# Routing lists: choosing the order in which the middle experts take their turns in the mixture loop

A Trainium2 kernel in raw Bass, reviewed for correctness before it was run.

## The reference

~~~python
import jax, jax.numpy as jnp
from jax import lax
import numpy as np
D_MODEL = 1024
BATCH = 1
SEQ = 512
DEPTH = 1
CONV_CH = D_MODEL
CONV_WIDTH = 31
HEAD_DIM = 64
N_Q_HEADS = D_MODEL // HEAD_DIM
N_KV_HEADS = N_Q_HEADS // 8
GROUP = N_Q_HEADS // N_KV_HEADS
WINDOW = 128
ROT_DIM = HEAD_DIM // 4
ROPE_THETA = 500000.0
W_CONV_COLS = 2 * CONV_CH
W_Q_COLS = N_Q_HEADS * HEAD_DIM
W_KV_COLS = N_KV_HEADS * HEAD_DIM
W_GATE_COLS = 2 * D_MODEL
IN_COLS = W_CONV_COLS + W_Q_COLS + 2 * W_KV_COLS + W_GATE_COLS
N_EXPERTS = 32
TOP_K = 4
D_EXPERT = D_MODEL
SWIGLU_LIMIT = 7.0
SWIGLU_ALPHA = 1.702
EXPERT_BLOCK = 128
RMS_EPS = 1e-5
LN_EPS = 1e-5
kernel_name = "hybrid_conformer_swa_sink_moe_block"
F32 = jnp.float32
def rms_norm(x, g):
    xf = x.astype(F32)
    y = xf * lax.rsqrt(jnp.mean(xf * xf, axis=-1, keepdims=True) + RMS_EPS)
    return (y * g.astype(F32)).astype(x.dtype)
def layer_norm(x, g, b):
    xf = x.astype(F32)
    mu = jnp.mean(xf, axis=-1, keepdims=True)
    var = jnp.mean(jnp.square(xf - mu), axis=-1, keepdims=True)
    y = (xf - mu) * lax.rsqrt(var + LN_EPS)
    return (y * g.astype(F32) + b.astype(F32)).astype(x.dtype)
def partial_rotary(x, positions):
    inv_freq = ROPE_THETA ** (-jnp.arange(0, ROT_DIM, 2, dtype=F32) / ROT_DIM)
    ang = positions.astype(F32)[..., None] * inv_freq
    cos = jnp.cos(ang)[:, :, None, :]
    sin = jnp.sin(ang)[:, :, None, :]
    xr = x[..., :ROT_DIM].astype(F32)
    x1, x2 = xr[..., : ROT_DIM // 2], xr[..., ROT_DIM // 2:]
    rot = jnp.concatenate([x1 * cos - x2 * sin, x2 * cos + x1 * sin], axis=-1)
    return jnp.concatenate([rot.astype(x.dtype), x[..., ROT_DIM:]], axis=-1)
def conformer_conv_branch(a, w_dw, b_dw, g_ln, b_ln, w_proj):
    val, gate = jnp.split(a, 2, axis=-1)
    c = val * jax.nn.sigmoid(gate)
    c = lax.conv_general_dilated(
        c, w_dw[:, None, :], window_strides=(1,),
        padding=[(CONV_WIDTH - 1, 0)],
        dimension_numbers=("NWC", "WIO", "NWC"),
        feature_group_count=CONV_CH) + b_dw
    c = layer_norm(c, g_ln, b_ln)
    c = jax.nn.silu(c)
    return c @ w_proj
def sliding_window_sink_attention(q, k, v, sinks):
    B, S = q.shape[0], q.shape[1]
    nb = S // WINDOW
    qb = q.reshape(B, nb, WINDOW, N_KV_HEADS, GROUP, HEAD_DIM)
    kb = k.reshape(B, nb, WINDOW, N_KV_HEADS, HEAD_DIM)
    vb = v.reshape(B, nb, WINDOW, N_KV_HEADS, HEAD_DIM)
    pad = jnp.zeros_like(kb[:, :1])
    kk = jnp.concatenate([jnp.concatenate([pad, kb[:, :-1]], axis=1), kb], axis=2)
    vv = jnp.concatenate([jnp.concatenate([pad, vb[:, :-1]], axis=1), vb], axis=2)
    scale = HEAD_DIM ** -0.5
    s = jnp.einsum("bnqhgd,bnkhd->bnhgqk", qb, kk, preferred_element_type=F32) * scale
    q_idx = jnp.arange(WINDOW)[:, None] + WINDOW
    k_idx = jnp.arange(2 * WINDOW)[None, :]
    rel = q_idx - k_idx
    band = (rel >= 0) & (rel < WINDOW)
    first = (jnp.arange(nb)[:, None, None] > 0) | (k_idx[None] >= WINDOW)
    mask = band[None] & first
    s = jnp.where(mask[None, :, None, None], s, -jnp.inf)
    sink = jnp.broadcast_to(sinks.astype(F32).reshape(1, 1, N_KV_HEADS, GROUP, 1, 1),
                            s.shape[:-1] + (1,))
    p = jax.nn.softmax(jnp.concatenate([s, sink], axis=-1), axis=-1)[..., :-1]
    o = jnp.einsum("bnhgqk,bnkhd->bnqhgd", p.astype(vv.dtype), vv)
    return o.reshape(B, S, N_Q_HEADS * HEAD_DIM)
def moe_ffn(u, w_router, b_router, w_mlp1, b_mlp1, w_mlp2, b_mlp2):
    B, S, D = u.shape
    t = u.reshape(-1, D)
    T = t.shape[0]
    n_assign = T * TOP_K
    logits = (t @ w_router + b_router).astype(F32)
    top_val, top_idx = lax.top_k(logits, TOP_K)
    gate = jax.nn.softmax(top_val, axis=-1)
    flat_e = top_idx.reshape(-1)
    flat_tok = jnp.arange(n_assign, dtype=jnp.int32) // TOP_K
    flat_g = gate.reshape(-1)
    order = jnp.argsort(flat_e)
    se = flat_e[order]
    counts = jnp.bincount(flat_e, length=N_EXPERTS)
    padded = (counts + EXPERT_BLOCK - 1) // EXPERT_BLOCK * EXPERT_BLOCK
    starts = jnp.cumsum(counts) - counts
    pstarts = jnp.cumsum(padded) - padded
    dest = pstarts[se] + jnp.arange(n_assign) - starts[se]
    n_blk = (n_assign + EXPERT_BLOCK - 1) // EXPERT_BLOCK + N_EXPERTS
    n_rows = n_blk * EXPERT_BLOCK
    row_tok = jnp.zeros((n_rows,), jnp.int32).at[dest].set(flat_tok[order])
    row_gate = jnp.zeros((n_rows,), F32).at[dest].set(flat_g[order])
    pends = jnp.cumsum(padded)
    blk_start = jnp.arange(n_blk) * EXPERT_BLOCK
    blk_e = jnp.minimum(jnp.sum(blk_start[:, None] >= pends[None, :], axis=1), N_EXPERTS - 1)
    xs = t[row_tok].reshape(n_blk, EXPERT_BLOCK, D)
    def expert_block(args):
        xb, e = args
        h = xb @ w_mlp1[e] + b_mlp1[e]
        glu, lin = jnp.split(h, 2, axis=-1)
        glu = jnp.minimum(glu, SWIGLU_LIMIT)
        lin = jnp.clip(lin, -SWIGLU_LIMIT, SWIGLU_LIMIT)
        a = glu * jax.nn.sigmoid(SWIGLU_ALPHA * glu) * (lin + 1)
        return a @ w_mlp2[e] + b_mlp2[e]
    ys = lax.map(expert_block, (xs, blk_e)).reshape(n_rows, D)
    out = jnp.zeros((T, D), u.dtype).at[row_tok].add(ys * row_gate[:, None].astype(ys.dtype))
    return out.reshape(B, S, D)
def setup_inputs(seed: int = 0) -> dict:
    key = jax.random.key(seed)
    ks = jax.random.split(key, 20)
    L, D, C, E, F = DEPTH, D_MODEL, CONV_CH, N_EXPERTS, D_EXPERT
    nrm = lambda k, shape, fan: jax.random.normal(k, shape, F32) * (fan ** -0.5)
    x = jax.random.normal(ks[0], (BATCH, SEQ, D), F32)
    positions = jnp.broadcast_to(jnp.arange(SEQ, dtype=jnp.int32), (BATCH, SEQ))
    return {
        "x": x,
        "positions": positions,
        "g_mix_norm": 1.0 + 0.02 * jax.random.normal(ks[1], (L, D), F32),
        "w_in": nrm(ks[2], (L, D, IN_COLS), D),
        "w_dw": nrm(ks[3], (L, CONV_WIDTH, C), CONV_WIDTH),
        "b_dw": 0.01 * jax.random.normal(ks[4], (L, C), F32),
        "g_conv_ln": 1.0 + 0.02 * jax.random.normal(ks[5], (L, C), F32),
        "b_conv_ln": 0.01 * jax.random.normal(ks[6], (L, C), F32),
        "w_conv_out": nrm(ks[7], (L, C, D), C),
        "attn_sinks": 0.5 * jax.random.normal(ks[8], (L, N_Q_HEADS), F32),
        "w_attn_out": nrm(ks[9], (L, N_Q_HEADS * HEAD_DIM, D), N_Q_HEADS * HEAD_DIM),
        "w_out": nrm(ks[10], (L, D, D), D),
        "g_ffn_norm": 1.0 + 0.02 * jax.random.normal(ks[11], (L, D), F32),
        "w_router": nrm(ks[12], (L, D, E), D),
        "b_router": 0.01 * jax.random.normal(ks[13], (L, E), F32),
        "w_mlp1": nrm(ks[14], (L, E, D, 2 * F), D),
        "b_mlp1": 0.01 * jax.random.normal(ks[15], (L, E, 2 * F), F32),
        "w_mlp2": nrm(ks[16], (L, E, F, D), F),
        "b_mlp2": 0.01 * jax.random.normal(ks[17], (L, E, D), F32),
        "g_final": 1.0 + 0.02 * jax.random.normal(ks[18], (D,), F32),
    }
def reference(x, positions, g_mix_norm, w_in, w_dw, b_dw, g_conv_ln, b_conv_ln, w_conv_out,
              attn_sinks, w_attn_out, w_out, g_ffn_norm, w_router, b_router,
              w_mlp1, b_mlp1, w_mlp2, b_mlp2, g_final):
    B, S, D = x.shape
    h = x
    split_at = np.cumsum([W_CONV_COLS, W_Q_COLS, W_KV_COLS, W_KV_COLS]).tolist()
    for l in range(DEPTH):
        u = rms_norm(h, g_mix_norm[l])
        proj = u @ w_in[l]
        a_conv, q, k, v, gates = jnp.split(proj, split_at, axis=-1)
        y_conv = conformer_conv_branch(a_conv, w_dw[l], b_dw[l], g_conv_ln[l],
                                       b_conv_ln[l], w_conv_out[l])
        q = partial_rotary(q.reshape(B, S, N_Q_HEADS, HEAD_DIM), positions)
        k = partial_rotary(k.reshape(B, S, N_KV_HEADS, HEAD_DIM), positions)
        v = v.reshape(B, S, N_KV_HEADS, HEAD_DIM)
        y_attn = sliding_window_sink_attention(q, k, v, attn_sinks[l]) @ w_attn_out[l]
        g_conv, g_attn = jnp.split(jax.nn.sigmoid(gates), 2, axis=-1)
        h = h + (g_conv * y_conv + g_attn * y_attn) @ w_out[l]
        u2 = rms_norm(h, g_ffn_norm[l])
        h = h + moe_ffn(u2, w_router[l], b_router[l], w_mlp1[l], b_mlp1[l],
                        w_mlp2[l], b_mlp2[l])
    return rms_norm(h, g_final)
_drawn_inputs = setup_inputs
def setup_inputs(seed=0):
    import zlib
    import numpy as np
    out = dict(_drawn_inputs(seed))
    spreads = {}
    factors = {'b_conv_ln': 2.803, 'attn_sinks': 5.901, 'b_mlp1': 8.0, 'b_mlp2': 8.0, 'g_final': 2.906}
    for name, (base, spread) in spreads.items():
        noise = np.random.default_rng([zlib.crc32(name.encode()), seed]).standard_normal(out[name].shape)
        drawn = base * np.exp(spread * noise) if base else spread * noise
        out[name] = __import__('jax').numpy.asarray(drawn.astype(out[name].dtype))
    for name, factor in factors.items():
        out[name] = (out[name] * factor).astype(out[name].dtype)
    return out
~~~

## The kernel before

This version passed the check below.

Parts that the change does not touch are left out, as marked.

~~~python
from contextlib import ExitStack
import numpy as np
import concourse.bass as bass
from concourse import mybir
F32 = mybir.dt.float32
F32R = mybir.dt.float32r
BF16 = mybir.dt.bfloat16
I32 = mybir.dt.int32
ALU = mybir.AluOpType
ACT = mybir.ActivationFunctionType
AX = mybir.AxisListType
P = 128
D = 1024
SEQ = 512
TT = SEQ // P
KB = D // P
TAPS = 31
TAPS_V = 25
TAPS_P = TAPS - TAPS_V
HALO = TAPS - 1
CW = SEQ + HALO
HEADS = 16
KV = 2
HD = 64
WIN = 128
SCALE = HD ** -0.5
EPS = 1e-5
E = 32
TOPK = 4
CAP = 96
G = 32
NG = CAP // G
K_EACH = 4
PAIRS = KB // 2
FC = 256
LIMIT = 7.0
ALPHA = 1.702
MORE = (SEQ * TOPK) // CAP
NSLOT = 4
LIST = 3
I_MEAN, I_VAR = 7, 11
NU = 16
C_CONV, C_Q, C_KV, C_GATE, C_COUT, C_AOUT, C_WOUT, N_CHUNK = 0, 16, 24, 28, 44, 52, 60, 68
SKIP = 27
C_LATE = C_COUT - 2
# ... lines 46 to 53 left out
K_ID, K_MEAN, K_ONE, K_ROT, K_MASK = 0, 128, 256, 384, 512
K_FREQ = K_MASK + 512
K_HALFPI = K_FREQ + 1
K_P = K_HALFPI + 1
K_E = K_P + 1
K_TILE = K_E + E
K_SEG = K_TILE + TT
K_W = K_SEG + P
B_TRI, B_ONE, B_SLOT = 0, 128, 256
HOT = NG * P + CAP
B_TOK = B_SLOT + HOT
B_W = B_TOK + TT * 3
V_DW, V_BDW, V_GLN, V_BLN, V_GMIX, V_BR = 0, 248, 256, 264, 272, 280
V_W = 281
TWO_PI = 2.0 * np.pi
PI_A = 6.28125
PI_B = float(np.floor((TWO_PI - PI_A) * 2**20) / 2**20)
PI_C = float(TWO_PI - PI_A - PI_B)
ROUND = 1.5 * 2.0**23
MASKED = -1e30
TAP_AT = {first + x: (block, x) for block, first in enumerate((4, 8, 12, 15, 19, 23, 26, 31)) for x in range(3)}
TAP_AT.update({28: (6, 1), 29: (6, 2)})
del TAP_AT[SKIP]
SUM_AT = {18: (1, 2), 22: (3,), 30: (4, 5), 34: (6,), 35: (7,)}
UNROUTED = 4096.0
NOWHERE = 1024.0
ROWS = SEQ * TOPK
SKIPPED = 4096.0
# ... lines 82 to 110 left out
def dense_half(nc, t):
# ... lines 112 to 114 left out
    with nc.Block() as block:
# ... lines 116 to 150 left out
        def _(pool):
# ... lines 152 to 154 left out
            def weight_rest(slot, hi, count):
                pool.wait_ge(t.s_whi, count)
                pool.tensor_tensor(t.wlo[:, slot, :], t.wring[:, slot, :], hi.bitcast(F32), ALU.subtract).then_inc(t.s_wlo, 1)
            def rest(x, hi, lo, k, count):
                pool.wait_ge(t.s_hi, count)
                pool.tensor_tensor(lo[:, k, :], x[:, k, :], hi[:, k, :].bitcast(F32), ALU.subtract).then_inc(t.s_lo, 1)
            def add_rows(which, rows, k):
                if k > 1:
                    pool.wait_ge(t.s_csum, which * (KB - 1) + k - 1)
                total = t.csum[:, which, :]
                pool.tensor_tensor(total, rows[:, 0, :] if k == 1 else total, rows[:, k, :], ALU.add).then_inc(t.s_csum, 1)
            def add_conv(k):
                pool.wait_ge(t.s_conv, k + 1)
# ... lines 168 to 349 left out
        def _(pe):
# ... lines 351 to 362 left out
            def scores(u):
# ... lines 364 to 370 left out
                for x in range(2):
                    for half in range(2):
                        rows = slice(half * HD, half * HD + HD)
                        mm = pe.matmul(bank[2 * (u % 2) + half][:, x * 2 * WIN:(x + 1) * 2 * WIN], t.qT[rows, hp + x, blk * WIN:(blk + 1) * WIN],
                                       t.kT[rows, kv, blk * WIN:(blk + 2) * WIN], start=True, stop=True)
# ... lines 376 to 390 left out
            for n in range(C_GATE, C_COUT):
# ... lines 392 to 413 left out
                if i >= I_MEAN:
                    for j in range(2 * (i - I_MEAN), min(2 * (i - I_MEAN) + 2, KB + KV)):
                        if j >= 2:
                            pe.wait_ge(t.s_rot, j - 1)
# ... lines 418 to 463 left out
            for k in range(KB):
# ... lines 465 to 467 left out
                for j in range(TT):
                    for c in range(2):
                        tok, col = slice(j * P, (j + 1) * P), slice(c * SEQ, (c + 1) * SEQ)
                        mm = parts(bank[2 * j + c][:, :], t.mix_hi[:, k, tok], t.mix_lo[:, k, tok], upper(t, n)[:, col], t.wlo[:, n % NSLOT, col],
                                   k == 0, k == KB - 1)
# ... lines 473 to 513 left out
            for c in range(LIST):
                mm = pe.matmul(bank[7][0:1, c * P:(c + 1) * P], t.listcol[:, c:c + 1], ident, start=True, stop=True)
            mm.then_inc(t.s_listrow, 1)
            pe.wait_ge(t.s_diag, 1)
            pe.matmul(bank[4][:, 0:P], t.kf[:, K_ONE:K_ONE + P], t.diag[:, :], start=True, stop=True).then_inc(t.s_first, 1)
        @block.vector
        def _(dve):
# ... lines 521 to 533 left out
            step.link(dve.tensor_copy(t.ang[:, :], t.pos_i[:, :]))
            step.link(dve.tensor_scalar(t.ang[:, :], t.ang[:, :], t.kf[:, K_FREQ:K_FREQ + 1], None, ALU.mult))
            step.link(dve.tensor_scalar(t.cos[:, :], t.ang[:, :], 1.0 / TWO_PI, ROUND, ALU.mult, ALU.add))
            step.link(dve.tensor_scalar(t.cos[:, :], t.cos[:, :], ROUND, None, ALU.subtract))
            for part in (PI_A, PI_B, PI_C):
                step.link(dve.scalar_tensor_tensor(t.ang[:, :], t.cos[:, :], -part, t.ang[:, :], ALU.mult, ALU.add))
            step.link(dve.tensor_scalar(t.ang[:, :], t.ang[:, :], 3.1415925, -3.1415925, ALU.min, ALU.max))
            dve.tensor_scalar(t.cos[:, :], t.ang[:, :], -1.0, None, ALU.mult).then_inc(t.s_ang, 1)
            dve.wait_ge(t.s_ang, 1)
            dve.tensor_tensor(t.cos[:, :], t.cos[:, :], t.ang[:, :], ALU.max).then_inc(t.s_ang, 1)
            dve.wait_ge(t.s_zero, 1)
            with dve.Fori(0, KB) as i:
# ... lines 546 to 554 left out
                conv.add(dve.tensor_scalar(even, tap(0), weight(0), t.chan[:, bass.ds(i + V_BDW, 1)], ALU.mult, ALU.add))
                conv.add(dve.tensor_scalar(odd, tap(1), weight(1), None, ALU.mult))
                for k in range(2, TAPS_V):
                    acc = odd if k % 2 else even
# ... lines 559 to 568 left out
            for k in range(KB):
                dve.tensor_tensor(t.cv[:, k, :], t.cv[:, k, :], bank[6][:, :], ALU.subtract).then_inc(t.s_cent, 1)
            dve.wait_ge(t.s_rope, 2)
            dve.wait_ge(t.s_evac, C_KV + KV)
# ... lines 573 to 585 left out
            def masked(u):
# ... lines 587 to 597 left out
                mx, sinks = t.mx[:, u, :], t.sinks[:, 4 * (u // 8 * 2 + u % 2):4 * (u // 8 * 2 + u % 2) + 4]
                step.link(dve.tensor_reduce(mx, t.sm[:, u % 2, :, :], AX.X, ALU.max))
                step.link(dve.scalar_tensor_tensor(mx, mx, SCALE, sinks, ALU.mult, ALU.max))
                step.link(dve.tensor_scalar(t.negm[:, u, :], mx, -1.0, None, ALU.mult))
                dve.tensor_tensor(t.esink[:, u, :], sinks, t.negm[:, u, :], ALU.add).then_inc(t.s_max, 1)
            def output_rest(u):
                dve.wait_ge(t.s_eo, u + 1)
                dve.tensor_tensor(heads_of(t.o_lo, u), halves(bank[6][:, 0:2 * WIN], WIN), heads_of(t.o_hi, u).bitcast(F32), ALU.subtract).then_inc(t.s_olo, 1)
            def gate_conv(k):
                dve.wait_ge(t.s_prod, used(C_COUT + k))
                dve.tensor_tensor(t.mix[:, k, :], bank[7][:, :], t.gates[:, k, :], ALU.mult).then_inc(t.s_merge, 1)
            def probabilities(u):
# ... lines 610 to 612 left out
                for x in range(4):
                    step.add(dve.tensor_scalar(t.sm[:, u % 2, x, :], t.sm[:, u % 2, x, :], t.rsum[:, u, x:x + 1], None, ALU.mult))
                step.sync()
                dve.sem_inc(t.s_prob, 1)
# ... lines 617 to 627 left out
                    dve.wait_ge(t.s_pv, u)
                dve.tensor_copy(t.pT[:, 1, :, :], halves(bank[5][:, :], P)).then_inc(t.s_ept1, 1)
                if u + 2 < NU:
                    masked(u + 2)
                if u + 1 < NU:
                    probabilities(u + 1)
                output_rest(u)
                if u % 2 == 0 and u:
                    gate_conv(u // 2 - 1)
            gate_conv(KB - 1)
            dve.wait_ge(t.s_merge, KB)
            for k in range(KB):
                dve.wait_ge(t.s_prod, used(C_AOUT + k))
                step.link(dve.tensor_tensor(t.odd[:, :], bank[(C_AOUT + k) % NSLOT][:, :], t.gates[:, KB + k, :], ALU.mult))
                dve.tensor_tensor(t.mix[:, k, :], t.mix[:, k, :], t.odd[:, :], ALU.add).then_inc(t.s_merge, 1)
                dve.wait_ge(t.s_merge, KB + k + 1)
            dve.wait_ge(t.s_x, 16)
            def residual(j):
                if j < TT - 1:
                    dve.wait_ge(t.s_rows, j + 1)
                else:
                    dve.wait_ge(t.s_prod, used(N_CHUNK - 1))
                for c in range(2):
                    dve.tensor_tensor(t.h[:, j, c * SEQ:(c + 1) * SEQ], t.h[:, j, c * SEQ:(c + 1) * SEQ], bank[2 * j + c][:, :], ALU.add).then_inc(t.s_h, 1)
            def normed(j):
                dve.wait_ge(t.s_root, 5 + j)
                step.link(dve.reciprocal(t.ss[:, j:j + 1], t.ss[:, j:j + 1]))
                dve.scalar_tensor_tensor(t.u2[:, j, :], t.h[:, j, :], t.ss[:, j:j + 1], t.gffn[:, :], ALU.mult, ALU.mult).then_inc(t.s_u2, 1)
            dve.wait_ge(t.s_late, 48)
            for j in range(TT):
                residual(j)
                if j:
                    dve.wait_ge(t.s_h, 2 * j)
                    normed(j - 1)
            dve.wait_ge(t.s_h, 2 * TT)
            normed(TT - 1)
            for j in range(TT):
                dve.wait_ge(t.s_ut, 2 * j + 2)
                dve.tensor_copy(t.u2T[:, 4:8, j * P:(j + 1) * P], halves(bank[2 * (j % 2) + 1][:, :], P)).then_inc(t.s_eut1, 1)
            dve.wait_ge(t.s_route, 1)
            dve.tensor_scalar(t.lT[:, :], bank[4][:, 0:P], t.chan[:, V_BR:V_BR + 1], None, ALU.add).then_inc(t.s_lt, 1)
            dve.wait_ge(t.s_route, 2)
            step.link(dve.tensor_copy(t.logits[:, :, :], halves(bank[5][:, 0:P], E)))
            for j in range(TT):
                step.add(dve.max(t.top[:, j, :], t.logits[:, j, :]))
            step.sync()
            dve.tensor_scalar(t.nv1[:, :].unsqueeze(2), t.top[:, :, 0:1], -1.0, None, ALU.mult).then_inc(t.s_top, 1)
            v4 = t.top[:, :, TOPK - 1:TOPK].to_broadcast([P, TT, E])
            step.add(dve.tensor_tensor(t.sel[:, :, :], t.logits[:, :, :], v4, ALU.is_gt))
            step.link(dve.tensor_tensor(t.tie[:, :, :], t.logits[:, :, :], v4, ALU.is_equal))
            step.link(dve.tensor_reduce(t.room[:, :], t.sel[:, :, :], AX.X, ALU.add))
            step.link(dve.tensor_scalar(t.room[:, :], t.room[:, :], -1.0, float(TOPK), ALU.mult, ALU.add))
            def running(out, x):
                step.link(dve.tensor_tensor_scan(flat(out), t.kf[:, K_SEG:K_SEG + P], flat(x), 0.0, ALU.mult, ALU.add))
            running(t.rank, t.tie)
            step.link(dve.tensor_tensor(t.rank[:, :, :], t.rank[:, :, :], t.room[:, :].unsqueeze(2).to_broadcast([P, TT, E]), ALU.is_le))
            step.link(dve.tensor_tensor(t.tie[:, :, :], t.tie[:, :, :], t.rank[:, :, :], ALU.mult))
            step.link(dve.tensor_tensor(t.sel[:, :, :], t.sel[:, :, :], t.tie[:, :, :], ALU.add))
            dve.tensor_copy(t.selb[:, :, :], t.sel[:, :, :]).then_inc(t.s_sel, 1)
            dve.wait_ge(t.s_gexp, TT)
            step.link(dve.tensor_tensor(t.gate[:, :, :], t.gexp[:, :, :], t.sel[:, :, :], ALU.mult))
            step.link(dve.tensor_reduce(t.room[:, :], t.gate[:, :, :], AX.X, ALU.add))
            step.link(dve.reciprocal(t.room[:, :], t.room[:, :]))
            dve.tensor_tensor(t.gate[:, :, :], t.gate[:, :, :], t.room[:, :].unsqueeze(2).to_broadcast([P, TT, E]), ALU.mult).then_inc(t.s_gate, 1)
            dve.wait_ge(t.s_route, 5)
            for j in range(TT):
                dve.tensor_scalar(t.gT[:, j, :], bank[5][:, P:2 * P], t.kf[:, K_TILE + j:K_TILE + j + 1], None, ALU.mult).then_inc(t.s_gT, 1)
            dve.wait_ge(t.s_route, 4)
            step.link(dve.tensor_scalar(t.tie[:, :, :], t.sel[:, :, :], -UNROUTED, UNROUTED, ALU.mult, ALU.add))
            step.link(dve.tensor_tensor(t.place[:, :, :], halves(bank[6][:, 0:TT * E], E), t.tie[:, :, :], ALU.add))
            step.link(dve.tensor_scalar(t.tie[:, :, :], t.place[:, :, :], float(CAP), None, ALU.is_lt))
            step.link(dve.tensor_tensor(t.sel[:, :, :], t.sel[:, :, :], t.tie[:, :, :], ALU.subtract))
            running(t.rank, t.tie)
            running(t.late, t.sel)
            step.link(dve.tensor_tensor(t.late[:, :, :], t.late[:, :, :], t.rank[:, :, E - 1:E].to_broadcast([P, TT, E]), ALU.add))
            step.add(dve.tensor_tensor(t.rank[:, :, :], t.rank[:, :, :], t.tie[:, :, :], ALU.mult))
            step.link(dve.tensor_tensor(t.late[:, :, :], t.late[:, :, :], t.sel[:, :, :], ALU.mult))
            step.link(dve.scalar_tensor_tensor(t.bring[:, :, :, 6], t.rank[:, :, :], 1.0, t.late[:, :, :], ALU.subtract, ALU.add))
            step.link(dve.tensor_copy(t.cnt[:, :], bank[7][:, 0:E]))
            step.link(dve.tensor_scalar(t.more[:, :], t.cnt[:, :], float(CAP), None, ALU.is_gt))
            for m in range(2, -(-SEQ // CAP)):
                step.link(dve.scalar_tensor_tensor(t.more[:, :], t.cnt[:, :], float(CAP * m), t.more[:, :], ALU.is_gt, ALU.add))
            step.link(dve.tensor_tensor_scan(t.run[:, :], t.kf[:, K_ONE:K_ONE + E], t.more[:, :], 0.0, ALU.mult, ALU.add))
            extra, own, before, isx = (t.tmp[:, c:c + 1] for c in range(4))
            pnum = t.kf[:, K_P:K_P + 1]
            step.link(dve.tensor_scalar(extra, pnum, float(E), None, ALU.subtract))
            step.add(dve.tensor_scalar(isx, pnum, float(E), None, ALU.is_ge))
            step.link(dve.tensor_scalar(t.below[:, :], t.run[:, :], extra, None, ALU.is_le))
            step.link(dve.tensor_reduce(own, t.below[:, :], AX.X, ALU.add))
            step.link(dve.tensor_tensor(t.below[:, :], t.below[:, :], t.more[:, :], ALU.mult))
            step.link(dve.tensor_reduce(before, t.below[:, :], AX.X, ALU.add))
            step.link(dve.tensor_scalar(own, own, float(E - 1), pnum, ALU.min, ALU.subtract))
            step.link(dve.tensor_tensor(own, own, isx, ALU.mult))
            step.add(dve.tensor_scalar(t.listcol[:, 0:1], own, pnum, None, ALU.add))
            step.link(dve.tensor_tensor(extra, extra, before, ALU.subtract))
            step.link(dve.tensor_scalar(extra, extra, 1.0, float(CAP), ALU.add, ALU.mult))
            step.link(dve.tensor_tensor(extra, extra, isx, ALU.mult))
            step.link(dve.tensor_scalar(isx, pnum, t.run[:, E - 1:E], float(E), ALU.subtract, ALU.is_ge))
            step.link(dve.scalar_tensor_tensor(extra, isx, NOWHERE, extra, ALU.mult, ALU.add))
            step.add(dve.tensor_scalar(t.listcol[:, 1:2], t.run[:, E - 1:E], pnum, float(E), ALU.subtract, ALU.add))
            step.link(dve.tensor_scalar(own, own, pnum, None, ALU.add))
            step.link(dve.tensor_scalar(t.below[:, :], t.kf[:, K_E:K_E + E], own, None, ALU.is_equal))
            step.link(dve.tensor_tensor(t.below[:, :], t.below[:, :], t.cnt[:, :], ALU.mult))
            step.link(dve.tensor_reduce(own, t.below[:, :], AX.X, ALU.add))
            step.link(dve.tensor_tensor(own, own, extra, ALU.subtract))
            step.link(dve.tensor_scalar(t.listcol[:, 2:3], own, 0.0, None, ALU.max))
            dve.sem_inc(t.s_list, 1)
            dve.tensor_scalar(t.diag[:, :], ident, extra, None, ALU.mult).then_inc(t.s_diag, 1)
            dve.wait_ge(t.s_listrow, 1)
            step.link(dve.tensor_copy(t.lists[:, :], bank[7][0:1, 0:LIST * P]))
            for j in range(TT):
                step.add(dve.tensor_copy(t.bring[:, j, :, 0:3], t.kb[:, B_TOK + 3 * j:B_TOK + 3 * j + 3].unsqueeze(1).to_broadcast([P, E, 3])))
            dve.wait_ge(t.s_gate, 1)
            dve.wait_ge(t.s_gT, TT)
            step.link(dve.tensor_copy(t.bring[:, :, :, 3], t.gate[:, :, :]))
            step.link(dve.tensor_tensor(t.gate[:, :, :], t.gate[:, :, :], t.bring[:, :, :, 3], ALU.subtract))
            step.link(dve.tensor_copy(t.bring[:, :, :, 4], t.gate[:, :, :]))
            step.link(dve.tensor_tensor(t.gate[:, :, :], t.gate[:, :, :], t.bring[:, :, :, 4], ALU.subtract))
            step.link(dve.tensor_copy(t.bring[:, :, :, 5], t.gate[:, :, :]))
            dve.wait_ge(t.s_first, 1)
            dve.tensor_copy(t.first[:, :], bank[4][:, 0:P]).then_inc(t.s_efirst, 1)
def mixture(nc, t):
    bank = t.bank
    ident = t.kf[:, K_ID:K_ID + P]
    PT, PX, PY = (5, 0, 1), (3, 4), (6, 7)
    with nc.Block() as block:
        def expert_of(eng, i):
            return eng.value_load(t.lists[0:1, bass.ds(i, 1)], min_val=0, max_val=E - 1)
        def piece_count(eng):
            return eng.value_load(t.lists[0:1, P:P + 1], min_val=E, max_val=E + MORE)
        @block.sync
        def _(sp):
            n = piece_count(sp)
            last = sp.value_load(t.lists[0:1, P + 1:P + 2], min_val=E - 1, max_val=E + MORE - 1)
            sp.dma_start(t.gfin[:, :], t.d_gfin.partition_broadcast(P)).then_inc(t.s_fin, 16)
            with sp.Fori(1, n) as i:
                e = expert_of(sp, i)
                for q in range(PAIRS):
                    sp.wait_ge(t.s_w1used, i * PAIRS + (q + 1 - PAIRS))
                    sp.dma_start(t.w1[:, 2 * q:2 * q + 2, :], t.d_w1[bass.ds(e, 1), q].rearrange("e p a n -> (e p) a n")).then_inc(t.s_w1[q], 16)
                for q in range(2):
                    sp.wait_ge(t.s_w2used, i * 2 + (q - 1))
                    sp.dma_start(t.w2[:, 2 * q:2 * q + 2, :, :],
                                 t.d_w2[bass.ds(e, 1), q].rearrange("e p j a n -> (e p) j a n")).then_inc(t.s_w2[q], 16)
            sp.wait_ge(t.s_scat, last * 16)
            for r in range(TOPK - 1):
                if r:
                    sp.wait_ge(t.s_w1used, last * PAIRS + r)
                sp.dma_start(t.early[r], t.d_y4[:, :, r, :]).then_inc(t.s_early[r], 16)
        @block.gpsimd
        def _(pool):
            n = piece_count(pool)
            def gather():
                pool.indirect_dma_start(out=t.xg[:, :], out_offset=None, in_=t.d_u2, in_offset=bass.IndirectOffsetOnAxis(ap=t.gidx[:, 0:1], axis=0),
                                        bounds_check=SEQ - 1, oob_is_err=False).then_inc(t.s_gather, 16)
            pool.memset(t.xg[:, :], 0.0).then_inc(t.s_blank, 1)
            pool.wait_ge(t.s_blank, 1)
            pool.wait_ge(t.s_gidx, 1)
            gather()
            with pool.Fori(0, n) as i:
                pool.wait_ge(t.s_gidx, i + 2)
                pool.wait_ge(t.s_xt, i * 2 + 2)
                pool.sem_inc(t.s_go, 1)
                gather()
                pool.wait_ge(t.s_ysb, i * NG + NG + 1)
                pool.wait_ge(t.s_sidx, i + 1)
                pool.sem_inc(t.s_go, 1)
                pool.indirect_dma_start(out=t.d_y, out_offset=bass.IndirectOffsetOnAxis(ap=t.sidx[:, 0:1], axis=0), in_=t.ysb[:, :],
                                        in_offset=None, bounds_check=ROWS - 1, oob_is_err=False).then_inc(t.s_scat, 16)
            pool.wait_ge(t.s_gather, n * 16 + 16)
            pool.wait_ge(t.s_scat, n * 16)
        @block.scalar
        def _(act):
            n = piece_count(act)
            def turn(i):
                act.wait_ge(t.s_xt, i * 2 + 1)
                act.activation(t.xe[:, 0:4, :], halves(bank[PX[0]][:, 0:4 * CAP], CAP), ACT.Copy).then_inc(t.s_xe, 1)
            turn(0)
            with act.Fori(0, n) as i:
                act.wait_ge(t.s_spread, i + 1)
                act.wait_ge(t.s_hfree, i * NG + NG)
                for half in range(2):
                    act.activation(t.b1[:, half * FC:(half + 1) * FC], bank[PY[half]][:, FC:], ACT.Copy).then_inc(t.s_b1, 1)
                for g in range(NG):
                    act.wait_ge(t.s_glu, i * NG + g + 1)
                    act.activation(t.sig[:, g, :], t.hb[:, g, 0:FC], ACT.Sigmoid, scale=ALPHA).then_inc(t.s_sig, 1)
# ... lines 814 to 816 left out
                for g in range(NG):
# ... lines 818 to 821 left out
                    for c in range(4):
                        token = slice(c * G, (c + 1) * G)
                        out = act.activation(t.ysb[g * G:(g + 1) * G, c * FC:(c + 1) * FC], bank[PY[g % 2]][token, 0:FC], ACT.Copy,
                                             scale=t.sgate[token, bass.ds(i * NG + g, 1)])
# ... lines 826 to 940 left out
        def _(dve):
# ... lines 942 to 945 left out
            def find(i, chain, base):
                e = expert_of(dve, i)
                for j in range(TT):
                    ins = dve.tensor_scalar(t.hot[:, j, :], t.kb[:, B_SLOT:B_SLOT + HOT], t.first[:, bass.ds(i, 1)],
                                            t.place[:, j, bass.ds(e, 1)], ALU.add, ALU.is_equal)
                    if j < TT - 1:
                        chain.add(ins)
# ... lines 953 to 974 left out
            def gated(i, g, chain, base):
# ... lines 976 to 982 left out
                dve.wait_ge(t.s_hfree, i * NG + g + 1 + NG)
                dve.tensor_scalar(t.hb[:, g, 0:FC], t.hb[:, g, 0:FC], LIMIT, None, ALU.min).then_inc(t.s_glu, 1)
                chain.link(dve.tensor_scalar(t.hb[:, g, FC:], t.hb[:, g, FC:], LIMIT, -LIMIT, ALU.min, ALU.max), base)
                dve.wait_ge(t.s_glu, i * NG + g + 1)
                chain.link(dve.scalar_tensor_tensor(t.a[:, g, :], t.hb[:, g, FC:], 1.0, t.hb[:, g, 0:FC], ALU.add, ALU.mult), base)
# ... lines 988 to 1004 left out
            STEPS = 3 + 7 + 2 * NG
# ... lines 1006 to 1028 left out
def finish(nc, t):
    with nc.Block() as block:
# ... lines 1031 to 1047 left out
        def _(dve):
            def total(j):
                dve.wait_ge(t.s_hin[j], 16)
                dve.tensor_tensor(t.h[:, j, :], t.h[:, j, :], t.u2[:, j, :], ALU.add).then_inc(t.s_sum, 1)
# ... lines 1052 to 1056 left out
            dve.wait_ge(t.s_fin, 16)
            total(0)
            for j in range(TT):
                if j < TT - 1:
                    total(j + 1)
                normed(j)
def build(nc, io):
    with ExitStack() as ctx:
# ... lines 1065 to 1070 left out
        t.d_xT = io["d_xT"]
        t.d_pos = io["d_pos"]
        t.d_sinks = io["d_sinks"]
        t.d_wr = io["d_wr"]
        t.d_gffn = io["d_gffn"]
        t.d_gfin = io["d_gfin"]
        t.d_b2 = io["d_b2"]
        t.d_b1 = io["d_b1"]
        t.d_w1 = io["d_w1"]
        t.d_w2 = io["d_w2"]
        t.out = io["out"]
        def sb(name, shape, dt=F32):
            return ctx.enter_context(nc.sbuf_tensor(name, shape, dt))
        def rounded(name, shape):
            tensor = sb(name, shape)
            place = nc.sbuf_base - 4 * shape[1]
            return tensor, nc.alloc_sbuf_tensor_at(name + "_r", tuple(shape), F32R, offset=place)
        def sem(name):
            return ctx.enter_context(nc.semaphore(name))
        def sems(name, n):
            return [sem(f"{name}_{i}") for i in range(n)]
        t.d_y = nc.dram_tensor("y_rows", (ROWS, D), F32, kind="Internal").ap()
        t.d_y4 = t.d_y.rearrange("(j p r) n -> p j r n", p=P, r=TOPK)
        t.d_u2 = nc.dram_tensor("u2_rows", (SEQ, D), F32, kind="Internal").ap()
        big, big_r = rounded("big", [P, 24576])
        t.w1 = big[:, 0:16384].rearrange("p (k n) -> p k n", k=KB)
        t.w2 = big[:, 16384:24576].rearrange("p (j a n) -> p j a n", j=4, a=2)
        t.qT = halves(big[:, 0:4096], SEQ)
        t.gates = halves(big[:, 4096:12288], SEQ)
        t.cT = halves(big[:, 12288:12288 + KB * CW], CW)
        t.cv = halves(big[:, 16640:20736], SEQ)
        t.kT = halves(big[:, 20736:22016], SEQ + WIN)
        t.v = halves(big[:, 22016:22656], P)
        t.vT = big[:, 22656:23168]
        t.csum = big[:, 23168:24192].rearrange("p (a n) -> p a n", n=512)
        t.cv_hi = t.mix_hi = halves(big_r[:, 12288:16384], SEQ)
        t.cv_lo = halves(big_r[:, 16640:20736], SEQ)
        xT, xT_r = rounded("xT", [P, 4096])
        t.xT = halves(xT[:, :], SEQ)
        t.u2 = halves(xT[:, :], D)
        t.early = (t.u2, halves(big[:, 0:4096], D), halves(big[:, 4096:8192], D))
        t.o_lo = halves(xT_r[:, :], SEQ)
        uT, uT_r = rounded("uT", [P, 4096])
        t.uT = halves(uT[:, :], SEQ)
        t.h = halves(uT[:, :], D)
        t.o_hi = t.u_lo = halves(uT_r[:, :], SEQ)
        ring, ring_r = rounded("ring", [P, 4096])
        t.wring, t.wlo = halves(ring[:, :], D), halves(ring_r[:, :], D)
        t.xg = ring[0:CAP, 0:1024]
        t.xe = halves(ring[:, 1024:1792], CAP)
        t.hb = halves(ring[:, 1792:3328], 2 * FC)
        t.sig = halves(ring[:, 3328:4096], FC)
        mix, mix_r = rounded("mix", [P, 4096])
        t.mix = t.u2T = halves(mix[:, :], SEQ)
        t.u_hi = t.mix_lo = halves(mix_r[:, :], SEQ)
        t.a = halves(mix[:, 0:768], FC)
        t.aT = mix[:, 768:1536].rearrange("p (g x n) -> p g x n", g=NG, x=2)
        t.ysb = mix[0:CAP, 1536:2560]
        t.hot = halves(mix[:, 2560:2560 + TT * HOT // 2].bitcast(BF16), HOT)
        sm, sm_r = rounded("sm", [P, 2048])
        t.sm = sm[:, :].rearrange("p (u x n) -> p u x n", u=2, x=4)
        t.gffn, t.b2 = sm[:, 0:1024], sm[:, 1024:2048]
        t.gfin = t.gffn
        t.hi_early = (sm_r[:, 0:1024], sm_r[:, 1024:2048])
        pT = sb("pT", [P, 1024])
        t.pT, t.b1all = pT[:, :].rearrange("p (k x n) -> p k x n", k=2, x=4), pT[:, 0:2 * FC]
        rope, rope_r = rounded("rope", [P, 1024])
        t.sin, t.cos, t.kb32 = rope[:, 0:512], rope[:, 512:1024], rope[:, 0:B_W]
        angles, angles_r = rounded("angles", [P, 1024])
        t.ang, t.pos_i = angles[:, 0:512], angles[:, 512:1024].bitcast(I32)
        t.xcos = halves(angles[:, :], 512)
        t.hi_late = (rope_r[:, :], angles_r[:, :])
        t.rstd, t.odd, t.b1 = (sb(x, [P, 512]) for x in ("rstd", "odd", "b1"))
        t.kf, t.kb, t.chan = sb("kf", [P, K_W]), sb("kb", [P, B_W], BF16), sb("chan", [P, V_W])
        t.sinks, t.wr, t.eps = sb("sinks_sb", [P, HEADS]), sb("wr", [P, KB * E]), sb("eps", [P, 1])
        t.negm, t.rsum, t.esink, t.mx = (sb(x, [P, NU, 4]) for x in ("negm", "rsum", "esink", "mx"))
        t.ss, t.nv1, t.room = (sb(x, [P, TT]) for x in ("ss", "nv1", "room"))
        t.lT, t.diag, t.first = (sb(x, [P, P]) for x in ("lT", "diag", "first"))
        t.gT = halves(t.odd[:, :], P)
        t.pick = t.lT
        t.logits, t.sel, t.tie, t.rank, t.gexp, t.gate, t.place = (
            sb(x, [P, TT, E]) for x in ("logits", "sel", "tie", "rank", "gexp", "gate", "place"))
        t.late = t.logits
        t.selb, t.top = sb("selb", [P, TT, E], BF16), sb("top", [P, TT, 8])
        t.cnt, t.more, t.run, t.below = (sb(x, [P, E]) for x in ("cnt", "more", "run", "below"))
        t.tmp, t.listcol, t.lists = sb("tmp", [P, 4]), sb("listcol", [P, LIST]), sb("lists", [1, LIST * P], I32)
        t.bring = sb("bring", [P, TT, E, 8], BF16)
        t.slot, t.rowf, t.gidx, t.sidx = sb("slot", [P, NG, 3]), sb("rowf", [CAP, 9]), sb("gidx", [CAP, 1], I32), sb("sidx", [CAP, 1], I32)
        t.srow, t.sgate = sb("srow", [CAP, 64]), sb("sgate", [P, NG * 64])
        t.bank = [ctx.enter_context(nc.psum_tensor(f"bank{i}", [P, 512], F32)) for i in range(8)]
        t.s_const = sem("s_const")
        t.s_kf = sem("s_kf")
        t.s_sq = sem("s_sq")
        t.s_sqodd = sem("s_sqodd")
        t.s_csum = sem("s_csum")
        t.s_lnsq = sem("s_lnsq")
        t.s_whi = sem("s_whi")
        t.s_wlo = sem("s_wlo")
        t.s_hi = sem("s_hi")
        t.s_lo = sem("s_lo")
        t.s_olo = sem("s_olo")
        t.s_vt = sem("s_vt")
        t.s_v = sem("s_v")
        t.s_stat = sem("s_stat")
        t.s_eps = sem("s_eps")
        t.s_root = sem("s_root")
        t.s_ang = sem("s_ang")
        t.s_rope = sem("s_rope")
        t.s_prod = sem("s_prod")
        t.s_evac = sem("s_evac")
        t.s_gated = sem("s_gated")
        t.s_cent = sem("s_cent")
        t.s_lnt = sem("s_lnt")
        t.s_lns = sem("s_lns")
        t.s_ln = sem("s_ln")
        t.s_max = sem("s_max")
        t.s_exp = sem("s_exp")
        t.s_pt = sem("s_pt")
        t.s_pv = sem("s_pv")
        t.s_ept0 = sem("s_ept0")
        t.s_ept1 = sem("s_ept1")
        t.s_eo = sem("s_eo")
        t.s_late = sem("s_late")
        t.s_h = sem("s_h")
        t.s_ss = sem("s_ss")
        t.s_ut = sem("s_ut")
        t.s_eut0 = sem("s_eut0")
        t.s_eut1 = sem("s_eut1")
        t.s_top = sem("s_top")
        t.s_gexp = sem("s_gexp")
        t.s_uT = sem("s_uT")
        t.s_rot = sem("s_rot")
        t.s_swap = sem("s_swap")
        t.s_conv = sem("s_conv")
        t.s_masked = sem("s_masked")
        t.s_score = sem("s_score")
        t.s_prob = sem("s_prob")
        t.s_merge = sem("s_merge")
        t.s_u2 = sem("s_u2")
        t.s_route = sem("s_route")
        t.s_lt = sem("s_lt")
        t.s_sel = sem("s_sel")
        t.s_gate = sem("s_gate")
        t.s_gT = sem("s_gT")
        t.s_acc = sem("s_acc")
        t.s_bias = sem("s_bias")
        t.s_diag = sem("s_diag")
        t.s_first = sem("s_first")
        t.s_efirst = sem("s_efirst")
        t.s_dve = sem("s_dve")
        t.s_tap = sem("s_tap")
        t.s_third = sem("s_third")
        t.s_tapped = sem("s_tapped")
        t.s_zero = sem("s_zero")
        t.s_scat = sem("s_scat")
        t.s_x = sem("s_x")
        t.s_u2out = sem("s_u2out")
        t.s_list = sem("s_list")
        t.s_listrow = sem("s_listrow")
        t.s_rows = sem("s_rows")
        t.s_xcos = sem("s_xcos")
        t.s_lna = sem("s_lna")
        t.s_blank = sem("s_blank")
        t.s_sum = sem("s_sum")
        t.s_w1used = sem("s_w1used")
        t.s_w2used = sem("s_w2used")
        t.s_gather = sem("s_gather")
        t.s_gidx = sem("s_gidx")
        t.s_xt = sem("s_xt")
        t.s_ysb = sem("s_ysb")
        t.s_sidx = sem("s_sidx")
# ... lines 1242 to 1275 left out
def constants():
# ... lines 1277 to 1279 left out
    kf[:, K_MEAN:K_MEAN + P] = 1.0 / D
    kf[:, K_ONE:K_ONE + P] = 1.0
    rot = HD // 8
    for head in range(2):
        for d in range(rot):
# ... lines 1285 to 1287 left out
            kf[head * HD + d, K_FREQ] = kf[head * HD + d + rot, K_FREQ] = freq
    q, k = np.arange(WIN)[:, None] + WIN, np.arange(2 * WIN)[None, :]
    band = (q - k >= 0) & (q - k < WIN)
    kf[:, K_MASK:K_MASK + 256] = np.where(band, 0.0, MASKED)
    kf[:, K_MASK + 256:K_MASK + 512] = np.where(band & (k >= WIN), 0.0, MASKED)
    kf[:, K_HALFPI] = np.pi / 2
    tile, token = p // G, p % G
    kf[:, K_TILE:K_TILE + TT] = p[:, None] // E == np.arange(TT)
    kf[:, K_SEG:K_SEG + P] = p[None, :] % E != 0
    kf[:, K_P] = p
    kf[:, K_E:K_E + E] = np.arange(E)
    kb = np.zeros((P, B_W), np.float32)
    kb[:, B_TRI:B_TRI + P] = p[:, None] < p[None, :]
    kb[:, B_ONE:B_ONE + P] = 1.0
    for g in range(NG):
        kb[:, B_SLOT + g * P:B_SLOT + (g + 1) * P] = g * G + token[None, :]
    kb[:, B_SLOT + NG * P:B_SLOT + HOT] = np.arange(CAP)
    for j in range(TT):
        kb[:, B_TOK + 3 * j:B_TOK + 3 * j + 3] = np.stack([np.full(P, 4 * P * j), 4 * p, np.ones(P)], 1)
    return kf, kb
def lay_out(a):
# ... lines 1309 to 1322 left out
    router_bias = np.tile(a["b_router"][0], TT).reshape(P, 1)
# ... lines 1324 to 1326 left out
    return {
# ... lines 1328 to 1332 left out
        "d_b2": np.tile(a["b_mlp2"][0], (TT, 1)), "d_b1": b1,
# ... lines 1334 to 1336 left out
def kernel(**inputs):
# ... lines 1338 to 1341 left out
    io = {name: nc.dram_tensor(f"in_{name}", x.shape, mybir.dt.from_np(x.dtype), kind="ExternalInput").ap() for name, x in arrays.items()}
    io["out"] = nc.dram_tensor("out_rows", (SEQ, D), F32, kind="ExternalOutput").ap()
# ... lines 1344 to 1347 left out
~~~

## The change

The change alternates experts with more than 64 tokens ("wide") and the rest ("thin") in the piece list, so that heavy and light pieces follow each other in the mixture loop. Expert 0 stays first, because its weights are loaded ahead, and expert 31 stays at turn 31. A running count of wide experts gives each middle expert a turn, and comparing turns with the partition number inverts this into `whose`, the expert of each turn. `whose` then takes the place of `pnum` wherever the list named an expert.

~~~diff
--- before.py
+++ after.py
@@ -709,24 +709,40 @@
                 step.link(dve.scalar_tensor_tensor(t.more[:, :], t.cnt[:, :], float(CAP * m), t.more[:, :], ALU.is_gt, ALU.add))
             step.link(dve.tensor_tensor_scan(t.run[:, :], t.kf[:, K_ONE:K_ONE + E], t.more[:, :], 0.0, ALU.mult, ALU.add))
             extra, own, before, isx = (t.tmp[:, c:c + 1] for c in range(4))
             pnum = t.kf[:, K_P:K_P + 1]
+            mid = slice(1, E - 1)
+            numbers, whose, room = t.kf[:, K_E:K_E + E], t.whose[:, 0:1], t.whose[:, 1:2]
+            wide, nwide, nthin, turnof = t.wide[:, mid], t.nwide[:, mid], t.nthin[:, mid], t.turnof[:, mid]
+            total = t.nwide[:, E - 2:E - 1]
+            step.add(dve.tensor_copy(t.turnof[:, :], numbers))
+            step.link(dve.tensor_scalar(wide, t.cnt[:, mid], float((NG - 1) * G), None, ALU.is_gt))
+            step.link(dve.tensor_tensor_scan(nwide, t.kf[:, K_ONE:K_ONE + E - 2], wide, 0.0, ALU.mult, ALU.add))
+            step.add(dve.tensor_tensor(nthin, numbers[:, mid], nwide, ALU.subtract))
+            step.link(dve.tensor_scalar(room, total, -1.0, float(E - 1), ALU.mult, ALU.add))
+            step.add(dve.scalar_tensor_tensor(turnof, nthin, total, nthin, ALU.min, ALU.add))
+            step.link(dve.scalar_tensor_tensor(nwide, nwide, room, nwide, ALU.min, ALU.add))
+            step.link(dve.scalar_tensor_tensor(nwide, nwide, 1.0, turnof, ALU.subtract, ALU.subtract))
+            step.link(dve.tensor_tensor(nwide, nwide, wide, ALU.mult))
+            step.link(dve.tensor_tensor(turnof, turnof, nwide, ALU.add))
+            step.link(dve.scalar_tensor_tensor(t.turnof[:, :], t.turnof[:, :], pnum, numbers, ALU.is_equal, ALU.mult))
+            step.link(dve.tensor_reduce(whose, t.turnof[:, :], AX.X, ALU.add))
             step.link(dve.tensor_scalar(extra, pnum, float(E), None, ALU.subtract))
             step.add(dve.tensor_scalar(isx, pnum, float(E), None, ALU.is_ge))
             step.link(dve.tensor_scalar(t.below[:, :], t.run[:, :], extra, None, ALU.is_le))
             step.link(dve.tensor_reduce(own, t.below[:, :], AX.X, ALU.add))
             step.link(dve.tensor_tensor(t.below[:, :], t.below[:, :], t.more[:, :], ALU.mult))
             step.link(dve.tensor_reduce(before, t.below[:, :], AX.X, ALU.add))
-            step.link(dve.tensor_scalar(own, own, float(E - 1), pnum, ALU.min, ALU.subtract))
+            step.link(dve.tensor_scalar(own, own, float(E - 1), whose, ALU.min, ALU.subtract))
             step.link(dve.tensor_tensor(own, own, isx, ALU.mult))
-            step.add(dve.tensor_scalar(t.listcol[:, 0:1], own, pnum, None, ALU.add))
+            step.add(dve.tensor_scalar(t.listcol[:, 0:1], own, whose, None, ALU.add))
             step.link(dve.tensor_tensor(extra, extra, before, ALU.subtract))
             step.link(dve.tensor_scalar(extra, extra, 1.0, float(CAP), ALU.add, ALU.mult))
             step.link(dve.tensor_tensor(extra, extra, isx, ALU.mult))
             step.link(dve.tensor_scalar(isx, pnum, t.run[:, E - 1:E], float(E), ALU.subtract, ALU.is_ge))
             step.link(dve.scalar_tensor_tensor(extra, isx, NOWHERE, extra, ALU.mult, ALU.add))
             step.add(dve.tensor_scalar(t.listcol[:, 1:2], t.run[:, E - 1:E], pnum, float(E), ALU.subtract, ALU.add))
-            step.link(dve.tensor_scalar(own, own, pnum, None, ALU.add))
+            step.link(dve.tensor_scalar(own, own, whose, None, ALU.add))
             step.link(dve.tensor_scalar(t.below[:, :], t.kf[:, K_E:K_E + E], own, None, ALU.is_equal))
             step.link(dve.tensor_tensor(t.below[:, :], t.below[:, :], t.cnt[:, :], ALU.mult))
             step.link(dve.tensor_reduce(own, t.below[:, :], AX.X, ALU.add))
             step.link(dve.tensor_tensor(own, own, extra, ALU.subtract))
@@ -1152,8 +1168,10 @@
             sb(x, [P, TT, E]) for x in ("logits", "sel", "tie", "rank", "gexp", "gate", "place"))
         t.late = t.logits
         t.selb, t.top = sb("selb", [P, TT, E], BF16), sb("top", [P, TT, 8])
         t.cnt, t.more, t.run, t.below = (sb(x, [P, E]) for x in ("cnt", "more", "run", "below"))
+        t.wide, t.nwide, t.nthin, t.turnof = (sb(x, [P, E]) for x in ("wide", "nwide", "nthin", "turnof"))
+        t.whose = sb("whose", [P, 2])
         t.tmp, t.listcol, t.lists = sb("tmp", [P, 4]), sb("listcol", [P, LIST]), sb("lists", [1, LIST * P], I32)
         t.bring = sb("bring", [P, TT, E, 8], BF16)
         t.slot, t.rowf, t.gidx, t.sidx = sb("slot", [P, NG, 3]), sb("rowf", [CAP, 9]), sb("gidx", [CAP, 1], I32), sb("sidx", [CAP, 1], I32)
         t.srow, t.sgate = sb("srow", [CAP, 64]), sb("sgate", [P, NG * 64])
~~~

## The check

The check is the build for the chip, then a run in the instruction-level simulator with its race detector on. The run must end, and the outputs must be finite and agree with the reference within bounds. The ways it can end:

A. it passes
B. a data race: two accesses to the same memory (SBUF, PSUM or DRAM) that nothing orders, a PSUM bank conflict among them
C. a semaphore race: a wait that different increments can meet, or an increment or clear that is not ordered with a wait and can change what the wait sees
D. deadlock or hang: instructions wait on each other for ever, whether the build finds the cycle, the simulator stops, or the run times out
E. NaN or inf turns up in an output or on the way
F. wrong values: finite, but they differ from the reference by more than the check allows
G. a read of memory that was never written or still holds another tile's data, or an access out of bounds
H. the build refuses the kernel: no space, an operand or instruction that the hardware rules do not allow, or a check of the builder such as low-precision accumulation
I. the chip stops the program with an error

## The review, before the run

**The permutation.** Let W be the number of wide experts among 1..30 and T = 30 − W.
- Thin j gets `min(j, W) + j`. Wide i gets `min(i, T+1) + i − 1`, since `room` is 31 − W.
- For W ≤ T, wide takes 1, 3, …, 2W−1 and thin takes 2, …, 2W, then 2W+1..30.
- For W > T, thin takes 2..2T and wide takes 1, 3, …, 2T+1, then 2T+2..30.
- Both cases cover 1..30 once. The select by `wide` is right: `(nwide − 1 − turnof) * wide + turnof`.
- Columns 0 and 31 of `turnof` keep 0 and 31 from the copy. All values are small integers, exact in fp32.

**Inverse and lists.** `(turnof == p) * numbers`, summed, gives the expert for p < 32 and 0 above. For p ≥ 32, `isx` is 1, so `(min(own, 31) − 0) * 1 + 0` is the old value. For p < 32 it is `whose`. The count lookup uses the same expert, and `extra` still goes by piece.

**Consumers.**
- The visible code reads expert numbers through `expert_of`. Piece 0 is still expert 0, whose weights `sp.Fori(1, n)` does not load.
- The early reads wait for `last * 16` and take ranks 0 to 2, so the final piece may write only rank 3. Expert 31 stays at turn 31 and extra pieces follow, so this holds.

**Uninitialised reads.** `wide`, `nwide` and `nthin` are touched only in columns 1..30. `total` is column 30, the last scan output. The 30-wide `K_ONE` slice matches the scan. Safe.

**Space.** The tensors add 520 bytes per partition. The visible allocations sum to about 211,300 bytes against about 212,992 usable on trn2 (the Trainium skill, SBUF page). It is tight but fits.

**Semaphores.** `add` and `link` appear to count on one chain, with only `link` waiting. No count outside the chain changes in the visible code. `s_list`, `s_diag` and `s_listrow` are as before.

**Order inside the Vector engine.** Two `add`/`link` pairs are independent: the copy into `turnof` beside `wide`, and `nthin` beside `room`, which both only read `nwide`. The third pair is not:

`step.add(dve.scalar_tensor_tensor(turnof, nthin, total, nthin, ALU.min, ALU.add))`
`step.link(dve.scalar_tensor_tensor(nwide, nwide, room, nwide, ALU.min, ALU.add))`

`total` is `t.nwide[:, E - 2:E - 1]`, a view of the last element of `nwide`, not a copy. The first instruction reads those four bytes per partition as its pointer scalar. The second rewrites `t.nwide[:, 1:31]`, which includes them. `add` puts no wait between the two, so nothing but issue order protects the read. This is a write after read on column 30.

On silicon the scalar would very probably be fetched in time, and the values would come out right. With the scalar fetched in time the result would be the same permutation. The question is whether the race detector accepts issue order on one engine.

The old code suggests that it does not:
- The merge loop writes `t.odd`, reads it into `t.mix`, then runs `dve.wait_ge(t.s_merge, KB + k + 1)` before the next trip. Only the reuse of `t.odd` needs that wait.
- `tensor_reduce(own, t.below…)` is linked before `t.below` is rewritten, although `own` is not needed until later.
- `extra * isx` is linked before `isx` is rewritten.

No visible pair in the old version leaves such a reuse open. The pair around `total` deserves the least trust. Linking the first instruction, or copying the total to its own column as was done for `room`, would close it.

Chances: A 0.36, B 0.56, C 0.01, D 0.01, E 0.005, F 0.02, G 0.01, H 0.02, I 0.005.

Forecast: B

## The result

The version failed with a data race.

~~~text
RaceCondition: Single-core race (core 0)
WRITE(nwide) without proper synchronization with prior op READ(nwide) which is DVE instruction #609, but this WRITE is only synchronized with DVE instructions through #608.
Prior Instruction I-4364 : DVE TensorScalarPtr wait:S[s_dve]>=215 out=[dt.float32@turnof_set+1:[[32, 128], [1, 30]]] in=[dt.float32@nthin_set+1:[[32, 128], [1, 30]], dt.float32@nwide_set+30:[[32, 128], [1, 1]], dt.float32@nthin_set+1:[[32, 128], [1, 30]]] op0=AluOpType.min reverse0=False op1=AluOpType.add reverse1=False apply_transpose=False is_tensor_scalar_addr=False is_scalar_tensor_tensor=True is_tensor_tensor_scan=False negate_second_output=False  update:S[s_dve]++1
Current Instruction I-4365 : DVE TensorScalarPtr out=[dt.float32@nwide_set+1:[[32, 128], [1, 30]]] in=[dt.float32@nwide_set+1:[[32, 128], [1, 30]], dt.float32@whose_set+1:[[2, 128], [1, 1]], dt.float32@nwide_set+1:[[32, 128], [1, 30]]] op0=AluOpType.min reverse0=False op1=AluOpType.add reverse1=False apply_transpose=False is_tensor_scalar_addr=False is_scalar_tensor_tensor=True is_tensor_tensor_scan=False negate_second_output=False  update:S[s_dve]++1
~~~

## The repair

A later version passed the same check. Against the failing version:

~~~diff
--- before.py
+++ after.py
@@ -713,19 +713,19 @@
             mid = slice(1, E - 1)
             numbers, whose, room = t.kf[:, K_E:K_E + E], t.whose[:, 0:1], t.whose[:, 1:2]
             wide, nwide, nthin, turnof = t.wide[:, mid], t.nwide[:, mid], t.nthin[:, mid], t.turnof[:, mid]
             total = t.nwide[:, E - 2:E - 1]
             step.add(dve.tensor_copy(t.turnof[:, :], numbers))
             step.link(dve.tensor_scalar(wide, t.cnt[:, mid], float((NG - 1) * G), None, ALU.is_gt))
             step.link(dve.tensor_tensor_scan(nwide, t.kf[:, K_ONE:K_ONE + E - 2], wide, 0.0, ALU.mult, ALU.add))
             step.add(dve.tensor_tensor(nthin, numbers[:, mid], nwide, ALU.subtract))
             step.link(dve.tensor_scalar(room, total, -1.0, float(E - 1), ALU.mult, ALU.add))
-            step.add(dve.scalar_tensor_tensor(turnof, nthin, total, nthin, ALU.min, ALU.add))
+            step.link(dve.scalar_tensor_tensor(turnof, nthin, total, nthin, ALU.min, ALU.add))
             step.link(dve.scalar_tensor_tensor(nwide, nwide, room, nwide, ALU.min, ALU.add))
             step.link(dve.scalar_tensor_tensor(nwide, nwide, 1.0, turnof, ALU.subtract, ALU.subtract))
             step.link(dve.tensor_tensor(nwide, nwide, wide, ALU.mult))
             step.link(dve.tensor_tensor(turnof, turnof, nwide, ALU.add))
             step.link(dve.scalar_tensor_tensor(t.turnof[:, :], t.turnof[:, :], pnum, numbers, ALU.is_equal, ALU.mult))
             step.link(dve.tensor_reduce(whose, t.turnof[:, :], AX.X, ALU.add))
             step.link(dve.tensor_scalar(extra, pnum, float(E), None, ALU.subtract))
             step.add(dve.tensor_scalar(isx, pnum, float(E), None, ALU.is_ge))
             step.link(dve.tensor_scalar(t.below[:, :], t.run[:, :], extra, None, ALU.is_le))
~~~

## Why

**The fault.** Two neighbouring lines of the new block touch the same column of `nwide` with no wait between them:

`step.add(dve.scalar_tensor_tensor(turnof, nthin, total, nthin, ALU.min, ALU.add))`
`step.link(dve.scalar_tensor_tensor(nwide, nwide, room, nwide, ALU.min, ALU.add))`

`total` is not a tensor of its own. It is `t.nwide[:, E - 2:E - 1]`, with E = 32, so column 30 of `nwide`. `nwide` is `t.nwide[:, mid]` with `mid = slice(1, E - 1)`, so columns 1 to 30. The first line reads column 30 as its pointer scalar, and the second line rewrites columns 1 to 30 in place. This is a write after a read, on column 30 of every partition.

**How the message arises.** The prior instruction, I-4364, writes `turnof_set+1` and reads `nwide_set+30:[[32, 128], [1, 1]]`, which is `total`. The current instruction, I-4365, writes `nwide_set+1:[[32, 128], [1, 30]]` and reads `whose_set+1`, which is `room`. These operands identify the two lines above without doubt.

I-4364 carries `wait:S[s_dve]>=215` and an increment of `s_dve`. The wait fits the `step.link` of the `room` line just before it: a link makes the code after it wait until the linked instruction has finished. I-4365 carries an increment but no wait, because the `turnof` line was issued with `step.add`. The last thing the engine had waited for was therefore the state at 215, before I-4364 finished. The tool says this as "only synchronized with DVE instructions through #608", while the read is #609. Both are instructions of one engine, and the detector does not take issue order as enough.

The other new uses of `step.add` are harmless. The copy into `t.turnof` runs beside a write of `wide`. The `nthin` line and the `room` line both only read `nwide`, and the `room` link comes before any rewrite.

**The repair.** It changes one word: the `turnof` line goes from `step.add` to `step.link`. A wait for that instruction's own increment now stands before the `nwide` rewrite. Counting from the message, the value would be 216. The read of column 30 is then complete before column 30 is written.

This cures the ordering rather than hiding it, since a real completion wait separates the two accesses. The rest of the diff is unchanged context. The repaired version passed the same check with the turn formulas, the inverse into `whose`, the list columns and the new tensors as they were. None of these had to change.

Copying `total` into a column of its own would also remove the overlap. That is not run.

**Not settled.** The run stopped at the detector, so it does not show whether the failing order would have produced wrong numbers. The body of `step` is left out. Its behaviour is read from its uses and from the waits in the message.

## On a chip

Nothing shown settles whether this pair would do harm on a chip. The Trainium skill's VectorE page reports stale data without a semaphore for a read after a write on one engine, but gives no measurement of a later write overtaking an earlier scalar read. If the write did win, the `min` would use `min(W, 31 − W) + W` instead of W, the count of wide middle experts, and by the code's arithmetic, for W from 1 to 14, some thin experts would get turns past 30 and some middle turns would be left without an expert.

## The review in hindsight

The review named the right pair and the right letter. The deciding step was resolving the alias: "`total` is `t.nwide[:, E - 2:E - 1]`, a view of the last element of `nwide`, not a copy." It also listed the three `add`/`link` pairs of the new block and asked, for each, whether the second instruction writes something the first reads.

The second decisive step was using the old code as evidence of the detector's strictness. The wait on `t.s_merge` before `t.odd` is reused, and the links before `t.below` and `isx` are rewritten, suggest that issue order on one engine is not accepted. The message confirms this with "only synchronized with DVE instructions through #608".

One sentence has no support: "On silicon the scalar would very probably be fetched in time, and the values would come out right." No page measures that order, so it should have been marked as unknown.

## What to carry to other kernels

When an instruction is issued without a wait, check the next writer of each of its inputs as well as the next reader of its output: the race detector here refused a write after a read between two consecutive instructions of one engine. Resolve every short name to its tensor and columns first, because a scalar such as `total` can be a view into a buffer that the next line rewrites in place. A computation on small tensors that updates its buffers in place needs this check at every place where the chain skips a wait.
